# A change to a kernel

A Trainium2 kernel in raw Bass. Each change is traced through the code before it is run; then its result is given, and at the end why.

## The inputs

From the reference program:

~~~python
D_MODEL = 1024
BATCH = 1
SEQ = 512
DEPTH = 2
MEM_LEN = 256
N_MIXERS = 2
X_HEADS = 4
X_HEAD_DIM = 64
X_WIDTH = X_HEADS * X_HEAD_DIM
MIX_WIDTH = D_MODEL - X_WIDTH
M_HEADS = 4
M_HEAD_DIM = MIX_WIDTH // M_HEADS
M_CHUNK = 64
CONV_W = 4
D_HEADS = 6
D_HEAD_DIM = MIX_WIDTH // (2 * D_HEADS)
Q_BLOCK = 128
ROPE_THETA = 10000.0
FFN_HIDDEN = ((-(-8 * D_MODEL // 3)) + 255) // 256 * 256
A_IN = 4 * MIX_WIDTH + 2 * M_HEADS + X_WIDTH
B_IN = 3 * MIX_WIDTH + X_WIDTH
N_A = (DEPTH + 1) // 2
N_B = DEPTH // 2
kernel_name = "hybrid_mlstm_diffattn_memxattn"
_drawn_inputs = setup_inputs
def setup_inputs(seed: int = 0) -> dict:
    key = jax.random.key(seed)
    ks = jax.random.split(key, 32)
    f32 = jnp.float32
    nrm = lambda k, shape, s: jax.random.normal(k, shape, f32) * s
    gain = lambda k, shape: 1.0 + 0.02 * jax.random.normal(k, shape, f32)
    x = jax.random.normal(ks[0], (BATCH, SEQ, D_MODEL), f32)
    mem = jax.random.normal(ks[1], (BATCH, MEM_LEN, D_MODEL), f32)
    offset = jax.random.randint(ks[2], (BATCH, 1), 0, 1024, dtype=jnp.int32)
    positions = offset + jnp.arange(SEQ, dtype=jnp.int32)[None, :]
    i_bias = 0.1 * jax.random.normal(ks[22], (N_A, M_HEADS), f32)
    f_bias = jnp.linspace(3.0, 6.0, M_HEADS, dtype=f32)[None, :] + 0.1 * jax.random.normal(ks[23], (N_A, M_HEADS), f32)
    return {
        "x": x,
        "mem": mem,
        "positions": positions,
        "norm1": gain(ks[3], (DEPTH, D_MODEL)),
        "w_out": nrm(ks[4], (DEPTH, D_MODEL, D_MODEL), D_MODEL ** -0.5),
        "xq_norm": gain(ks[5], (DEPTH, X_HEAD_DIM)),
        "xk_norm": gain(ks[6], (DEPTH, X_HEAD_DIM)),
        "mem_norm": gain(ks[7], (DEPTH, D_MODEL)),
        "w_mem_kv": nrm(ks[8], (DEPTH, D_MODEL, 2 * X_WIDTH), D_MODEL ** -0.5),
        "norm2": gain(ks[9], (DEPTH, D_MODEL)),
        "w_gate_up": nrm(ks[10], (DEPTH, D_MODEL, 2 * FFN_HIDDEN), D_MODEL ** -0.5),
        "w_down": nrm(ks[11], (DEPTH, FFN_HIDDEN, D_MODEL), FFN_HIDDEN ** -0.5),
        "a_w_in": nrm(ks[12], (N_A, D_MODEL, A_IN), D_MODEL ** -0.5),
        "a_conv_w": nrm(ks[13], (N_A, CONV_W, 2 * MIX_WIDTH), CONV_W ** -0.5),
        "a_conv_b": nrm(ks[14], (N_A, 2 * MIX_WIDTH), 0.02),
        "a_gate_b": jnp.concatenate([i_bias, f_bias], axis=-1),
        "a_head_norm": gain(ks[15], (N_A, M_HEADS, M_HEAD_DIM)),
        "b_w_in": nrm(ks[16], (N_B, D_MODEL, B_IN), D_MODEL ** -0.5),
        "b_q_norm": gain(ks[17], (N_B, D_HEAD_DIM)),
        "b_k_norm": gain(ks[18], (N_B, D_HEAD_DIM)),
        "b_lambda": nrm(ks[19], (N_B, 4, D_HEAD_DIM), 0.1),
        "b_subln": gain(ks[20], (N_B, 2 * D_HEAD_DIM)),
    }
def setup_inputs(seed=0):
    import zlib
    import numpy as np
    out = dict(_drawn_inputs(seed))
    spreads = {}
    factors = {'xq_norm': 8.0,
     'xk_norm': 8.0,
     'mem_norm': 8.0,
     'norm2': 2.951,
     'a_conv_b': 7.073,
     'a_head_norm': 4.744,
     'b_q_norm': 8.0,
     'b_k_norm': 8.0,
     'b_subln': 6.802}
    for name, (base, spread) in spreads.items():
        noise = np.random.default_rng([zlib.crc32(name.encode()), seed]).standard_normal(out[name].shape)
        drawn = base * np.exp(spread * noise) if base else spread * noise
        out[name] = __import__('jax').numpy.asarray(drawn.astype(out[name].dtype))
    for name, factor in factors.items():
        out[name] = (out[name] * factor).astype(out[name].dtype)
    return out
~~~

## The kernel

This version passes the check below. Parts that the changes do not touch are left out, as marked.

~~~python
import math
from contextlib import ExitStack
import concourse.bass as bass
import numpy as np
from concourse import mybir
F32 = mybir.dt.float32
F32R = mybir.dt.float32r
I32 = mybir.dt.int32
ALU = mybir.AluOpType
ACT = mybir.ActivationFunctionType
AX = mybir.AxisListType
P = 128
D = 1024
SEQ = 512
MEM = 256
KD = D // P
# ... lines 17 to 21 left out
MH = 4
# ... lines 23 to 33 left out
LAMBDA_INIT = 0.8 - 0.6 * math.exp(-0.3 * 1)
# ... lines 35 to 39 left out
C_ID, C_BD, C_ROT, C_NEG, C_BIG, C_SEL, C_GSEL, C_INV = 0, 128, 256, 384, 512, 640, 640 + MH * P, 640 + MH * P + 8
N_CON = C_INV + 1
def constants():
    c = np.zeros((P, N_CON), np.float32)
    r = np.arange(P)
    c[:, C_ID:C_ID + P] = np.eye(P)
    c[:, C_BD:C_BD + P] = r[:, None] // 64 == r[None, :] // 64
    rot = np.zeros((P, P), np.float32)
# ... lines 48 to 50 left out
    c[:, C_NEG:C_NEG + P] = np.where(r[None, :] > r[:, None], -1e30, 0.0)
    c[:, C_BIG:C_BIG + P] = np.where(r[None, :] < r[:, None], 1e30, 0.0)
# ... lines 53 to 56 left out
    inv = np.power(np.float32(10000.0), -np.arange(32, dtype=np.float32) * np.float32(2.0) / np.float32(64))
    c[:, C_INV] = inv[r % 32]
# ... lines 59 to 66 left out
SEG = [(0, 8), (8, 8), (16, 6)]
N_FFN = 2 * HC + KD * len(SEG)
T_FFN = [T_OUT[0] + KD, 0]
T_B = T_FFN[0] + N_FFN
T_XB = T_B + 3 * MC
T_OUT[1] = T_XB + 2
T_FFN[1] = T_OUT[1] + KD
N_TILES = T_FFN[1] + N_FFN
def seg_base(layer, s):
    return T_FFN[layer] + sum(2 * n + KD for _, n in SEG[:s])
def tile_k(n):
    for layer in range(2):
        for s, (_, nh) in enumerate(SEG):
            down = seg_base(layer, s) + 2 * nh
            if down <= n < down + KD:
                return nh
    return 8
def hybrid_trunk(nc, x, mem, positions, w_out, w_mem_kv, w_gate_up, w_down, a_w_in, a_gate_b, b_w_in,
                 b_lambda, prm_rows, con, out):
    ctx = ExitStack()
    with ctx:
        def sb(name, shape, dt=F32, scope=ctx):
            return scope.enter_context(nc.sbuf_tensor(name, shape, dt))
# ... lines 90 to 92 left out
        xT = sb("xT", [P, KD, SEQ])
        Hh = sb("Hh", [P, KD, SEQ], F32R)
        Hl = sb("Hl", [P, KD, SEQ], F32R)
# ... lines 96 to 100 left out
        cn = sb("cn", [P, N_CON])
# ... lines 102 to 106 left out
        hpi = sb("hpi", [P, 1])
# ... lines 108 to 114 left out
        ident = cn[:, C_ID:C_ID + P]
        bdiag = cn[:, C_BD:C_BD + P]
        rotm = cn[:, C_ROT:C_ROT + P]
        half_sel = bdiag[:, 0:P:64]
        neg_mask = cn[:, C_NEG:C_NEG + P]
        big_mask = cn[:, C_BIG:C_BIG + P]
        tmp = [sb(f"tmp{i}", [P, 516]) for i in range(8)]
# ... lines 122 to 125 left out
        mT = sb("mT", [P, KD, MEM], scope=s0)
        msq = sb("msq", [P, KD, MEM], scope=s0)
# ... lines 128 to 149 left out
        QKP = sb("QKP", [P, 2, 2, SEQ], scope=sB)
# ... lines 151 to 155 left out
        QT = sb("QT", [P, 2, SEQ], scope=sB)
        QR = sb("QR", [P, 2, SEQ], scope=sB)
        cosT = sb("cosT", [P, SEQ], scope=sB)
        sinT = sb("sinT", [P, SEQ], scope=sB)
# ... lines 160 to 162 left out
        posi = sb("posi", [P, SEQ], I32, scope=sB)
# ... lines 164 to 177 left out
        dense_done = sem("dense_done")
        dense_free = sem("dense_free")
# ... lines 180 to 255 left out
        pos_in = sem("pos_in")
# ... lines 257 to 261 left out
        ang = sem("ang")
        trig = sem("trig")
# ... lines 264 to 271 left out
        bqt = sem("bqt")
# ... lines 273 to 310 left out
        t512 = [t[:, 0:SEQ] for t in tmp]
        X_SQ = [[t512[0], t512[2]], [t512[0], t512[1]]]
        X_P = [[slots(flat(QK[:, 6:10]), MEM), slots(flat(V[:])[:, 0:2048], MEM)],
               [slots(flat(PB[:])[:, 0:2048], MEM), slots(flat(QT[:]), MEM) + slots(flat(QR[:]), MEM)]]
# ... lines 315 to 318 left out
        X_NM, X_RS, X_RQ = [nmA, nmX], [rsA, rsX], [rqA, rqB]
        block = ctx.enter_context(nc.Block())
        @block.sync
        def _(sp):
# ... lines 323 to 348 left out
            for layer in range(2):
                if layer == 1:
                    for c in range(MC):
                        for j in range(3):
                            n = T_B + 3 * c + j
                            load(n, n % RAW, wview(bw, 0, 8, j * MIX + c * P), 8)
                    run(T_XB, 2, bw, 0, 8, lambda j: 3 * MIX + j * P)
                run(T_OUT[layer], KD, w_out[layer], 0, 8, lambda j: j * P, 4 * P)
                for s, (h0, nh) in enumerate(SEG):
# ... lines 358 to 360 left out
                    run(base + 2 * nh, KD, w_down[layer], h0 * P, nh, lambda j: j * P, 4 * P)
            ov = out[0].rearrange("(t p) n -> p t n", p=P)
            for k in range(KD):
                sp.wait_ge(ot_out, k + 1)
                sp.dma_start(ov[:, :, k * P:(k + 1) * P], o_st[:, k % 2]).then_inc(o_store[k % 2], 16)
            for j in range(2):
                sp.wait_ge(o_store[j], 16 * KD // 2)
        @block.gpsimd
        def _(pool):
            nc.gpsimd.memset(ones[:], 1.0).then_inc(set_done, 1)
            nc.gpsimd.memset(epsc[:], EPS).then_inc(set_done, 1)
            nc.gpsimd.memset(hpi[:], math.pi / 2).then_inc(set_done, 1)
            nc.gpsimd.memset(eps64[:], XH_DIM * EPS).then_inc(set_done, 1)
            for n in range(N_TILES):
# ... lines 375 to 378 left out
                nc.gpsimd.tensor_scalar(w_hi[:, sl, 0:nk], w_raw[:, raw, 0:nk], 0.0, 1.0, ALU.add,
                                        ALU.mult).then_inc(w_round, 1)
                pool.wait_ge(w_round, n + 1)
                nc.gpsimd.tensor_tensor(w_lo[:, sl, 0:nk], w_raw[:, raw, 0:nk],
                                        w_hi[:, sl, 0:nk].bitcast(F32), ALU.subtract).then_inc(w_split, 1)
        @block.scalar
        def _(act):
            link_n = [0]
            def link(ins):
                link_n[0] += 1
                ins.then_inc(ach, 1)
                act.wait_ge(ach, link_n[0])
            act.dma_start(cn[:], con).then_inc(con_in, 16)
# ... lines 392 to 405 left out
            def mem_hi(l):
                for k in range(KD):
                    nc.scalar.activation(flat(Ah[:, 4 * l:4 * l + 4])[:, k * MEM:(k + 1) * MEM],
                                         mT[:, k], ACT.Copy,
                                         scale=gcol[:, R_MN + 8 * l + k:R_MN + 8 * l + k + 1]).then_inc(mhi, 1)
# ... lines 411 to 413 left out
            nc.scalar.activation(rm[:], PS[:, 3, 0:MEM], ACT.Sqrt, scale=1.0 / D, bias=epsc[:]).then_inc(mstd_done, 1)
# ... lines 415 to 418 left out
            def x_chunk(k, grow):
# ... lines 420 to 423 left out
                nc.scalar.activation(tmp[6 + n % 2][:, 0:SEQ], xT[:, k], ACT.Square).then_inc(xsq, 1)
                nc.scalar.activation(Hh[:, k], xT[:, k], ACT.Copy,
                                     scale=gcol[:, grow + k:grow + k + 1]).then_inc(h_hi, 1)
            def x_std(i):
                act.wait_ge(ss_done, i + 1)
                nc.scalar.activation(rinv[:], PS[:, SS_BANK], ACT.Sqrt, scale=1.0 / D, bias=epsc[:]).then_inc(std_done, 1)
# ... lines 430 to 439 left out
            act.wait_ge(dense_free, 2)
            nc.scalar.activation(kvs[:], flat(kv[:, 0, 0:2]), ACT.Square).then_inc(ksq, 1)
            x_std(0)
            for l in range(2):
                if l == 1:
                    act.wait_ge(dense_free, 6)
# ... lines 446 to 448 left out
                nc.scalar.activation(kvs[:], PS[:, 4 + l], ACT.Sqrt, scale=1.0 / XH_DIM, bias=epsc[:]).then_inc(kstd, 1)
# ... lines 450 to 452 left out
            link(nc.scalar.activation(tmp[0][0:MH, 0:SEQ], PS[0:MH, 3], ACT.Identity, bias=gb[:, 1:2]))
            link(nc.scalar.activation(tmp[1][0:MH, 0:SEQ], tmp[0][0:MH, 0:SEQ], ACT.Abs))
            link(nc.scalar.activation(tmp[1][0:MH, 0:SEQ], tmp[1][0:MH, 0:SEQ], ACT.Exp, scale=-1.0))
            nc.scalar.activation(tmp[1][0:MH, 0:SEQ], tmp[1][0:MH, 0:SEQ], ACT.Ln, bias=1.0).then_inc(lnf_done, 1)
# ... lines 457 to 460 left out
            nc.scalar.activation(emT[:], amT[:, 1], ACT.Exp, scale=-1.0).then_inc(em_done, 1)
# ... lines 462 to 467 left out
            def head_weights(h):
# ... lines 469 to 471 left out
                for s in range(NT):
                    a = amT[:, 0, s, h:h + 1]
                    nc.scalar.activation(WT[:, W_OFF[s]:W_OFF[s] + P], tmp[1][:, s * P:(s + 1) * P], ACT.Exp,
                                         scale=-1.0, bias=a).then_inc(wt_ready, 1)
                    if s < NT - 1:
                        nc.scalar.activation(WT[:, W_OFF[s] + P:W_OFF[s] + SEQ - s * P], PS[:, 4, (s + 1) * P:SEQ],
                                             ACT.Exp, scale=-1.0, bias=a).then_inc(wt_ready, 1)
# ... lines 479 to 488 left out
            def head_high(h):
                act.wait_ge(hrec, h + 1)
                for t in range(2, NT):
                    nc.scalar.activation(t512[4][:, (t - 2) * MHD:(t - 1) * MHD], PS[:, 5, (t - 2) * VW:(t - 2) * VW + MHD],
                                         ACT.Copy, scale=rcA[:, 3, t:t + 1]).then_inc(hn_high, 1)
            def cross_sq(l, c):
                act.wait_ge(dense_free, (T_XA, T_XB)[l] + c + 1)
                nc.scalar.activation(X_SQ[l][c], (xqA, xqB)[l][:, c], ACT.Square).then_inc(xq_sq, 1)
            def cross_std(l):
                act.wait_ge(xq_ss, l + 1)
                nc.scalar.activation(X_RQ[l][:], PS[:, XSS_BANK[l], 0:16].rearrange("p (a t h) -> p a t h", a=2, t=NT),
                                     ACT.Sqrt, bias=eps64[:]).then_inc(xq_std, 1)
            def out_gate(c0, c1):
                act.wait_ge(dense_free, T_O + c1)
# ... lines 503 to 506 left out
                    nc.scalar.activation(Ah[:, c], QK[:, c], ACT.Copy).then_inc(mix_hi, 1)
            for h in range(MH):
                head_weights(h)
                if h == MH - 1:
                    out_gate(0, DONE_MC)
                    mixer_hi(0, DONE_MC)
                head_num(h)
                if h == MH - 2:
                    cross_sq(0, 0)
                    cross_sq(0, 1)
                if h == MH - 1:
                    cross_std(0)
                head_std(h)
                head_high(h)
            def cross_exp(l, c):
                i = 2 * l + c
                for hd in range(2):
                    if hd == 1 and c == 1:
                        cross_p(l, 0)
                    for t in range(NT):
                        act.wait_ge(xmax, 4 * i + 2 * hd + t // 2 + 1)
                        j = 4 * hd + t
                        nc.scalar.activation(X_P[l][c][j], PS[:, X_BANK[c] + 2 * hd + t // 2, (t % 2) * MEM:(t % 2 + 1) * MEM],
                                             ACT.Exp, scale=X_RQ[l][:, c, t, hd:hd + 1],
                                             bias=X_NM[l][:, 8 * c + j:8 * c + j + 1],
                                             accum_out=X_RS[l][:, 8 * c + j:8 * c + j + 1]).then_inc(xexp, 1)
            def cross_p(l, c):
                act.wait_ge(xrec, 2 * (2 * l + c) + 2)
                for t in range(NT):
                    p = X_P[l][c][4 + t]
                    r = 8 * c + 4 + t
                    nc.scalar.activation(p, p, ACT.Copy, scale=X_RS[l][:, r:r + 1]).then_inc(xp_second, 1)
            def cross_pt(l, c):
                i = 2 * l + c
                for j in range(4):
                    act.wait_ge(xpt_done, 4 * i + j + 1)
                    nc.scalar.activation(X_PT[l][c][j], PS[:, X_BANK[c] + j], ACT.Copy).then_inc(xpt_ready, 1)
            def cross_hi(l, c):
                act.wait_ge(xo_done, 2 * l + c + 1)
                nc.scalar.activation(Ah[:, MC + c], PS[:, X_BANK[c]], ACT.Copy).then_inc(xo_hi, 1)
            cross_exp(0, 0)
            cross_exp(0, 1)
            cross_p(0, 1)
            cross_pt(0, 0)
            cross_pt(0, 1)
            cross_hi(0, 0)
            out_gate(DONE_MC, MC)
            mixer_hi(DONE_MC, MC)
            cross_hi(0, 1)
            def x_phase(grow, base):
                for k in range(KD):
                    act.wait_ge(dense_free, base + k + 1)
                    x_chunk(k, grow)
            def ffn(l):
                n0 = l * HC
                for s, (h0, nh) in enumerate(SEG):
                    base = seg_base(l, s)
                    with act.Fori(0, nh) as i:
                        act.wait_ge(dense_free, i * 2 + (base + 1))
                        nc.scalar.activation(tmp[0][:, 0:SEQ], tmp[1][:, 0:SEQ], ACT.Silu).then_inc(silu_done, 1)
# ... lines 567 to 576 stand in the diff
                act.wait_ge(dense_free, T_B + 3 * c + 2)
                if c >= 1:
                    act.wait_ge(bqr, c)
                for r in range(0, P, 32):
                    src = r + 32 if r % 64 == 0 else r - 32
                    act.dma_start(QKR[r:r + 32], QKP[src:src + 32, c % 2]).then_inc(rot_in, 16)
                if c >= 1:
                    act.wait_ge(bss, c)
                nc.scalar.activation(QS[:], QKP[:, c % 2], ACT.Square).then_inc(bsq, 1)
            def b_std(c):
                act.wait_ge(bss, c + 1)
                if c >= 1:
                    act.wait_ge(bkr, c)
                nc.scalar.activation(rqk[:], PS[:, 6, 0:16].rearrange("p (a t h) -> p a t h", a=2, t=NT), ACT.Sqrt,
                                     bias=eps64[:]).then_inc(bqk_std, 1)
            def b_ostd(c):
                act.wait_ge(bosq, NT * (c + 1))
                if c >= 1:
                    act.wait_ge(bo_norm, c)
                nc.scalar.activation(ro_all[:], roB[:], ACT.Sqrt, scale=1.0 / P, bias=epsc[:]).then_inc(bo_std, 1)
            def b_v(c):
                act.wait_ge(bvt_done, c + 1)
                if c >= 2:
                    act.wait_ge(bpv, c - 1)
                nc.scalar.activation(VB[:, c % 2], PS[:, 2].rearrange("p (t n) -> p t n", t=NT), ACT.Copy).then_inc(bv_ready, 1)
            def b_exp(c, u):
                t = NT - 1 - u
                n = 4 * c + u
                act.wait_ge(bmax, n + 1)
                if c >= 1:
                    act.wait_ge(bt_done, 4 * (c - 1) + u + 1)
                for hd in range(2):
                    j = (8 * c + 2 * u + hd) % 64
                    nc.scalar.activation(PB[:, hd, W_OFF[u]:W_OFF[u] + (t + 1) * P], PS[:, 6 - 2 * (u % 2) + hd, 0:(t + 1) * P],
                                         ACT.Exp, scale=rqk_all[:, 0, t, hd:hd + 1],
                                         bias=nmB[:, j:j + 1], accum_out=rsB[:, j:j + 1]).then_inc(bexp, 1)
            def b_at(c, u):
                t = NT - 1 - u
                act.wait_ge(bt_done, 4 * c + u + 1)
                if c >= 1 and u == 0:
                    act.wait_ge(bpv, c)
                nc.scalar.activation(ATB[:, 0:t + 1, t * P:(t + 1) * P],
                                     PS[:, 2 + u % 2, 0:(t + 1) * P].rearrange("p (a n) -> p a n", n=P),
                                     ACT.Copy).then_inc(bat_ready, 1)
            def b_osq(c):
                act.wait_ge(bpv, c + 1)
                if c >= 1:
                    act.wait_ge(bosq, NT * c)
                    act.wait_ge(bo_std, c)
                for t in range(NT):
                    nc.scalar.activation(t512[6][:, t * P:(t + 1) * P], PS[:, 4, t * P:(t + 1) * P], ACT.Square,
                                         accum_out=roB[:, t:t + 1]).then_inc(bosq, 1)
            def b_hi(c):
# ... lines 630 to 639 stand in the diff
                    b_osq(c - 1)
                    b_ostd(c - 1)
                    b_hi(c - 1)
                if c + 1 == MC:
                    cross_sq(1, 0)
                b_exp(c, 0)
                b_v(c)
                b_exp(c, 1)
                if c + 1 < MC:
                    b_sq(c + 1)
                else:
                    cross_sq(1, 1)
                b_exp(c, 2)
                b_exp(c, 3)
                for u in range(NT):
                    b_at(c, u)
            cross_std(1)
            b_osq(MC - 1)
            b_ostd(MC - 1)
            b_hi(MC - 1)
            cross_exp(1, 0)
            cross_exp(1, 1)
            cross_p(1, 1)
            cross_pt(1, 0)
            cross_pt(1, 1)
            cross_hi(1, 0)
            cross_hi(1, 1)
            x_phase(R_N2 + 8, T_OUT[1])
            x_std(3)
            ffn(1)
            for k in range(KD):
                act.wait_ge(ot_done, k + 1)
                if k >= 2:
                    act.wait_ge(o_store[k % 2], 16 * (k // 2))
                nc.scalar.activation(o_st[:, k % 2].rearrange("p t n -> p (t n)"), PS[:, 2 + k % 2], ACT.Copy).then_inc(ot_out, 1)
        @block.vector
        def _(dve):
            link_n = [0]
            def link(ins):
                link_n[0] += 1
                ins.then_inc(vch, 1)
                dve.wait_ge(vch, link_n[0])
            def col(r):
                return gcol[:, r:r + 1]
            nc.vector.memset(tmp[2][:, 0:CONV - 1], 0.0)
            nc.vector.memset(tmp[3][:, 0:CONV - 1], 0.0)
            dve.wait_ge(prm_t, 1)
            nc.vector.tensor_copy(gcol[:], PS[:, 2, 0:N_PRM]).then_inc(g_ready, 1)
            dve.wait_ge(g_ready, 1)
            link(nc.vector.tensor_tensor(gx[:, 0:2], gcol[:, R_XQ:R_XQ + 2], gcol[:, R_XK:R_XK + 2], ALU.mult))
            nc.vector.tensor_scalar(gx[:, 2:3], col(R_SL), 1.0 - LAMBDA_INIT, None, ALU.mult)
            link(nc.vector.tensor_scalar(gx[:, 4:5], col(R_BK), 8.0, None, ALU.mult))
            nc.vector.tensor_copy(gx[:, 3:4], col(R_BQ)).then_inc(gx_ready, 1)
            def mem_lo(l):
                for k in range(KD):
                    dve.wait_ge(mhi, 8 * l + k + 1)
                    lo, hi = (flat(A[:, 4 * l:4 * l + 4])[:, k * MEM:(k + 1) * MEM] for A in (Al, Ah))
                    nc.vector.scalar_tensor_tensor(lo, mT[:, k], col(R_MN + 8 * l + k), hi.bitcast(F32),
                                                   ALU.mult, ALU.subtract).then_inc(mg_ready, 1)
            mem_lo(0)
            dve.wait_ge(mstd_done, 1)
            link(nc.vector.reciprocal(rm[:], rm[:]))
            def mem_out(n):
                dve.wait_ge(dense_done, n + 1)
                nc.vector.tensor_tensor(kv[:, n // 4, n % 4], PS[:, n % 2, 0:MEM], rm[:], ALU.mult).then_inc(dense_free, 1)
            xn = [0]
            def x_chunk(k, grow):
                n = xn[0]
                xn[0] += 1
                sq = tmp[6 + n % 2][:, 0:SEQ]
# ... lines 710 to 712 left out
                else:
                    dve.wait_ge(xsq_used, n)
                    nc.vector.tensor_tensor(acc[:], acc[:], sq, ALU.add).then_inc(xsq_used, 1)
                dve.wait_ge(h_hi, n + 1)
                nc.vector.scalar_tensor_tensor(Hl[:, k], xT[:, k], col(grow + k), Hh[:, k].bitcast(F32),
                                               ALU.mult, ALU.subtract).then_inc(h_ready, 1)
            def x_rinv(i):
                dve.wait_ge(std_done, i + 1)
                link(nc.vector.reciprocal(rinv[:], rinv[:]))
# ... lines 722 to 728 left out
            link(nc.vector.tensor_tensor(lamw[:], lamv[0:1, 0:4:2], lamv[0:1, 1:4:2], ALU.mult))
            nc.vector.tensor_reduce(lame[0:1, 0:2], lamw[:], AX.X, ALU.add).then_inc(lam_s, 1)
# ... lines 731 to 735 left out
            nc.vector.scalar_tensor_tensor(lame[0:1, 0:1], lame[0:1, 2:3], LAMBDA_INIT, lame[0:1, 3:4],
                                           ALU.add, ALU.subtract).then_inc(lam_d, 1)
            def k_norm(l):
                dve.wait_ge(kstd, l + 1)
                link(nc.vector.reciprocal(kvs[:], kvs[:]))
# ... lines 741 to 743 left out
            def scaled_out(n, dst):
                dve.wait_ge(dense_done, n + 1)
                nc.vector.tensor_tensor(dst, PS[0:dst.shape[0], n % 2], rinv[0:dst.shape[0], :], ALU.mult).then_inc(dense_free, 1)
            scaled_out(T_GATE, tmp[4][0:8, 0:SEQ])
            k_norm(0)
            def conv(i, j):
                raw, n0 = tmp[2 + j], T_QK + j
                dve.wait_ge(dense_done, i * 2 + (n0 + 1))
                nc.vector.tensor_tensor(raw[:, CONV - 1:CONV - 1 + SEQ], PS[:, n0 % 2], rinv[:], ALU.mult).then_inc(dense_free, 1)
                dve.wait_ge(dense_free, i * 2 + (n0 + 1))
# ... lines 754 to 757 left out
                nc.vector.tensor_scalar(y, raw[:, 3:3 + SEQ], w(R_CW + 3 * QKC), w(R_CB), ALU.mult, ALU.add).then_inc(conv_step, 1)
                for tap in (2, 1, 0):
                    dve.wait_ge(conv_step, i * 6 + (3 * j + 3 - tap))
                    nc.vector.scalar_tensor_tensor(y, raw[:, tap:tap + SEQ], w(R_CW + tap * QKC), y, ALU.mult,
                                                   ALU.add).then_inc(conv_step if tap else conv_done, 1)
# ... lines 763 to 768 left out
            F, L = tmp[0][0:MH, 0:SEQ], tmp[1][0:MH, 0:SEQ]
            b_row, a_row = tmp[5][0:MH, 0:SEQ], tmp[6][0:MH, 0:SEQ]
            dve.wait_ge(lnf_done, 1)
            link(nc.vector.scalar_tensor_tensor(L, F, 0.0, L, ALU.min, ALU.subtract))
            link(nc.vector.memset(tmp[7][0:MH, 0:SEQ], 1.0))
            link(nc.vector.tensor_tensor_scan(b_row, tmp[7][0:MH, 0:SEQ], L, 0.0, ALU.mult, ALU.add))
            link(nc.vector.scalar_tensor_tensor(a_row, PS[0:MH, 2], gb[:, 0:1], b_row, ALU.add, ALU.subtract))
            link(nc.vector.tensor_tensor_scan(Mrow[:], a_row, a_row, 0.0, ALU.max, ALU.max))
            nc.vector.tensor_tensor(tmp[0][0:MH, 0:SEQ], Mrow[:], b_row, ALU.add).then_inc(a_ready, 1)
# ... lines 778 to 783 left out
            for c in range(MC):
                if c >= 2:
                    dve.wait_ge(vT_done, c - 1)
                scaled_out(T_V + c, tmp[4 + c % 2][:, 0:SEQ])
            def head_diag(h):
# ... lines 789 to 791 left out
                nc.vector.tensor_tensor(tmp[1][:, 0:SEQ].rearrange("p (t n) -> p t n", t=NT),
                                        PS[:, 4].rearrange("p (t n) -> p t n", t=NT),
                                        big_mask.rearrange("p (a n) -> p a n", a=1).broadcast_to([P, NT, P]),
                                        ALU.add).then_inc(dg_ready, 1)
# ... lines 796 to 802 left out
            def head_cols(h):
# ... lines 804 to 810 left out
                link(nc.vector.scalar_tensor_tensor(half, den, -1.0, emT[:, :, h].rearrange("p (a b) -> p a b", a=2),
                                                    ALU.mult, ALU.max))
                link(nc.vector.tensor_tensor(half, half, den, ALU.max))
                link(nc.vector.tensor_scalar(d, d, 2.0 ** 57, EPS ** 0.5, ALU.min, ALU.mult))
                link(nc.vector.tensor_tensor(d2, d, d, ALU.mult))
                nc.vector.scalar_tensor_tensor(arg, ss, 1.0 / MHD, d2, ALU.mult, ALU.add).then_inc(hd2, 1)
# ... lines 817 to 829 left out
            def cross_rq(l):
                dve.wait_ge(xq_std, l + 1)
                link(nc.vector.reciprocal(X_RQ[l][:], X_RQ[l][:]))
# ... lines 833 to 836 left out
                    nc.vector.tensor_tensor(QK[:, c], QK[:, c], SO[:, c], ALU.mult).then_inc(mix_t, 1)
            def mixer_lo(c0, c1):
                for c in range(c0, c1):
                    dve.wait_ge(mix_hi, c + 1)
                    nc.vector.tensor_tensor(Al[:, c], QK[:, c], Ah[:, c].bitcast(F32), ALU.subtract).then_inc(mix_lo, 1)
            for h in range(MH):
                head_diag(h)
                head_p(h)
                if h == MH - 1:
                    mixer_out(0, DONE_MC)
                scaled_out(*fill[2 * h])
                if h == MH - 1:
                    mixer_lo(0, DONE_MC)
                head_cols(h)
                if h == MH - 1:
                    scaled_out(*fill[2 * h + 1])
                    cross_rq(0)
                head_out(h)
                if h < MH - 1:
                    scaled_out(*fill[2 * h + 1])
            def cross_max(l, c, after=None):
                i = 2 * l + c
                nm = X_NM[l]
                for b in range(4):
                    hd, t0 = b // 2, 2 * (b % 2)
                    o = nm[:, 8 * c + 2 * b:8 * c + 2 * b + 2]
                    dve.wait_ge(xs_done, 4 * i + b + 1)
                    link(nc.vector.tensor_reduce(o, PS[:, X_BANK[c] + b].rearrange("p (a n) -> p a n", a=2), AX.X,
                                                 ALU.max, negate=True))
                    nc.vector.tensor_tensor(o, o, X_RQ[l][:, c, t0:t0 + 2, hd], ALU.mult).then_inc(xmax, 1)
                    if after:
                        after(b)
            def cross_p(l, c, hd):
                i = 2 * l + c
                dve.wait_ge(xexp, 8 * i + 4 * hd + 4)
                r = X_RS[l][:, 8 * c + 4 * hd:8 * c + 4 * hd + 4]
                nc.vector.reciprocal(r, r).then_inc(xrec, 1)
                if hd == 0:
                    dve.wait_ge(xrec, 2 * i + 1)
                    for t in range(NT):
                        p = X_P[l][c][t]
                        nc.vector.tensor_scalar(p, p, r[:, t:t + 1], None, ALU.mult).then_inc(xp_ready, 1)
            def cross_lo(l, c):
                dve.wait_ge(xo_hi, 2 * l + c + 1)
                nc.vector.tensor_tensor(Al[:, MC + c], PS[:, X_BANK[c]], Ah[:, MC + c].bitcast(F32),
                                        ALU.subtract).then_inc(xo_ready, 1)
            cross_max(0, 0)
            cross_p(0, 0, 0)
            cross_max(0, 1, after=lambda b: cross_p(0, 0, 1) if b == 1 else None)
            cross_p(0, 1, 0)
            cross_p(0, 1, 1)
            cross_lo(0, 0)
            mixer_out(DONE_MC, MC)
            mixer_lo(DONE_MC, MC)
            cross_lo(0, 1)
            def x_add(n, k):
                dve.wait_ge(dense_done, n + 1)
                nc.vector.tensor_tensor(xT[:, k], xT[:, k], PS[:, n % 2], ALU.add).then_inc(dense_free, 1)
            def x_phase(base, grow):
# ... lines 896 to 901 stand in the diff
                    base = seg_base(l, s)
                    f0 = n0 + h0
                    with dve.Fori(0, nh) as i:
                        dve.wait_ge(dense_done, i * 2 + (base + 1))
                        nc.vector.tensor_tensor(tmp[1][:, 0:SEQ], PS[:, base % 2], rinv[:], ALU.mult).then_inc(dense_free, 1)
                        dve.wait_ge(dense_done, i * 2 + (base + 2))
                        nc.vector.tensor_tensor(tmp[2][:, 0:SEQ], PS[:, (base + 1) % 2], rinv[:], ALU.mult).then_inc(dense_free, 1)
                        dve.wait_ge(dense_free, i * 2 + (base + 2))
                        dve.wait_ge(silu_done, i + (f0 + 1))
                        nc.vector.tensor_tensor(tmp[3][:, 0:SEQ], tmp[0][:, 0:SEQ], tmp[2][:, 0:SEQ], ALU.mult).then_inc(gu_ready, 1)
                        dve.wait_ge(f_hi, i + (f0 + 1))
                        one = tmp[3][:, 0:SEQ].rearrange("p (a n) -> p a n", a=1)
# ... lines 914 to 920 stand in the diff
                                xk_ = xT[:, bass.ds(i * 2 + j, 1)]
                                b = (down + j) % 2
                                nc.vector.tensor_tensor(xk_, xk_, PS[:, b:b + 1], ALU.add).then_inc(dense_free, 1)
                    elif grow is not None:
                        x_phase(down, grow)
                    else:
                        for k in range(KD):
                            x_add(down + k, k)
            x_phase(T_OUT[0], R_N2)
            x_rinv(1)
            ffn(0, R_N1 + 8)
# ... lines 932 to 950 stand in the diff
                for i in range(2):
                    nc.vector.scalar_tensor_tensor(QT[:, i], q2[:, i], gx[:, 3 + i:4 + i], cosT[:], ALU.mult, ALU.mult).then_inc(bqt, 1)
                dve.wait_ge(rot_in, 64 * (c + 1))
                for i in range(2):
                    nc.vector.scalar_tensor_tensor(QR[:, i], QKR[:, i], grot[:, i:i + 1], sinT[:], ALU.mult, ALU.mult).then_inc(bqt, 1)
                dve.wait_ge(bqt, 4 * c + 4)
                nc.vector.tensor_tensor(QR[:], QR[:], QT[:], ALU.add).then_inc(bqr, 1)
            def b_norm(c):
                dve.wait_ge(bqk_std, c + 1)
                link(nc.vector.reciprocal(rqk_all[:], rqk[:]))
                nc.vector.tensor_copy(t512[4].rearrange("p (t h n) -> p (t h) n", t=NT, h=2),
                                      rqk_all[:, 1].rearrange("p t (h a) -> p (t h) a", a=1).broadcast_to([P, 2 * NT, 64])).then_inc(bn_ready, 1)
            def b_onorm(c):
                dve.wait_ge(bo_std, c + 1)
                link(nc.vector.reciprocal(ro_all[:], ro_all[:]))
                nc.vector.tensor_tensor(t512[5].rearrange("p (t n) -> p t n", t=NT), PS[:, 4].rearrange("p (t n) -> p t n", t=NT),
                                        ro_all[:].rearrange("p (t a) -> p t a", a=1).broadcast_to([P, NT, P]),
                                        ALU.mult).then_inc(bo_norm, 1)
            def b_knorm(c):
                dve.wait_ge(bk_bc, c + 1)
                dve.wait_ge(bqr, c + 1)
                nc.vector.tensor_tensor(QR[:, 1], QR[:, 1], PS[:, 7], ALU.mult).then_inc(bkr, 1)
            def b_max(c, u):
                t, b = NT - 1 - u, 6 - 2 * (u % 2)
                n = 4 * c + u
                dve.wait_ge(bs_done, n + 1)
                dg = PS[:, b:b + 2, t * P:(t + 1) * P]
                link(nc.vector.tensor_tensor(dg, dg, neg_mask.rearrange("p (a n) -> p a n", a=1).broadcast_to([P, 2, P]), ALU.add))
                j = (8 * c + 2 * u) % 64
                link(nc.vector.tensor_reduce(nmB[:, j:j + 2], PS[:, b:b + 2, 0:(t + 1) * P], AX.X, ALU.max, negate=True))
                nc.vector.tensor_tensor(nmB[:, j:j + 2], nmB[:, j:j + 2], rqk_all[:, 0, t], ALU.mult).then_inc(bmax, 1)
            def b_prob(c, u):
                t = NT - 1 - u
                n = 4 * c + u
                j = (8 * c + 2 * u) % 64
                w = slice(W_OFF[u], W_OFF[u] + (t + 1) * P)
                dve.wait_ge(bexp, 2 * n + 2)
                link(nc.vector.reciprocal(rsB[:, j:j + 2], rsB[:, j:j + 2]))
                link(nc.vector.tensor_scalar(PB[:, 1, w], PB[:, 1, w], rsB[:, j + 1:j + 2], lam[:], ALU.mult, ALU.mult))
                nc.vector.scalar_tensor_tensor(PB[:, 0, w], PB[:, 0, w], rsB[:, j:j + 1], PB[:, 1, w], ALU.mult,
                                               ALU.subtract).then_inc(ba_ready, 1)
            def b_lo(c):
                dve.wait_ge(bmix_hi, c + 1)
                nc.vector.scalar_tensor_tensor(Al[:, c], PS[:, 5], gx[:, 2:3], Ah[:, c].bitcast(F32), ALU.mult,
                                               ALU.subtract).then_inc(bmix_lo, 1)
            for c in range(MC):
                n = T_B + 3 * (c + 1)
                last = c + 1 == MC
                if c == 0:
                    dve.wait_ge(trig, 2)
                b_rope(c)
                b_norm(c)
                if c >= 1:
                    b_onorm(c - 1)
                scaled_out(n, xqB[:, 0] if last else QKP[:, (c + 1) % 2, 0])
                b_knorm(c)
                if c >= 1:
                    b_lo(c - 1)
                b_max(c, 0)
                scaled_out(n + 1, xqB[:, 1] if last else QKP[:, (c + 1) % 2, 1])
                b_max(c, 1)
                b_prob(c, 0)
                b_max(c, 2)
                b_prob(c, 1)
                b_max(c, 3)
                b_prob(c, 2)
                b_prob(c, 3)
                if not last:
                    if c >= 1:
                        dve.wait_ge(bvt_done, c)
                    scaled_out(n + 2, t512[2 + (c + 1) % 2])
            cross_rq(1)
            b_onorm(MC - 1)
            cross_max(1, 0, after=lambda b: b_lo(MC - 1) if b == 1 else None)
            cross_p(1, 0, 0)
            cross_max(1, 1, after=lambda b: cross_p(1, 0, 1) if b == 1 else None)
            cross_p(1, 1, 0)
            cross_p(1, 1, 1)
            cross_lo(1, 0)
            cross_lo(1, 1)
            x_phase(T_OUT[1], R_N2 + 8)
            x_rinv(3)
            ffn(1, None)
        @block.tensor
        def _(pe):
            def mm(out_, a, b, start=True, stop=True):
                return nc.tensor.matmul(out_, a, b, start=start, stop=stop)
            pe.wait_ge(con_in, 16)
            pe.wait_ge(prm_in, 16)
            nc.tensor.transpose(PS[:, 2, 0:N_PRM], prm[0:N_PRM, :], ident[0:N_PRM, 0:N_PRM]).then_inc(prm_t, 1)
            pe.wait_ge(mem_in, 16)
            def tr_group(g, blocks):
                if g >= 4:
                    pe.wait_ge(tr_free, g - 3)
                for j, b in enumerate(blocks):
                    last = nc.tensor.transpose(PS[:, 4 + g % 4, j * P:(j + 1) * P], b, ident)
                last.then_inc(tr_done, 1)
            for g in range(4):
                tr_group(g, [m_st[:, t, (2 * g + a) * P:(2 * g + a + 1) * P] for a in range(2) for t in range(MT_TILES)])
            def tile(i, n0, hi, lo, nk=8, step=2, ready=None, n=SEQ, after=None):
                sl = n0 % SPLIT
                pe.wait_ge(w_split, i * step + (n0 + 1))
                if not (isinstance(i, int) and n0 + step * i < 2):
                    pe.wait_ge(dense_free, i * step + (n0 - 1))
                for k in range(nk):
                    if ready:
                        for s_, v_ in ready(k):
                            pe.wait_ge(s_, v_)
                    for j, (w, a) in enumerate(((w_hi, hi), (w_hi, lo), (w_lo, hi))):
                        last = mm(PS[:, sl, 0:n], w[:, sl, k], a(k), start=(k == 0 and j == 0), stop=(k == nk - 1 and j == 2))
                    if k == nk - 1:
                        last.then_inc(dense_done, 1)
                    if after:
                        after(k)
# ... lines 1065 to 1068 left out
            def m_tile(n):
                l = n // 4
                def part(A):
                    return lambda k: A[:, 4 * l:4 * l + 4].rearrange("p a n -> p (a n)")[:, k * MEM:(k + 1) * MEM]
                tile(0, n, part(Ah), part(Al), n=MEM, ready=(lambda k: [(mg_ready, 8 * l + k + 1)]) if n % 4 == 0 else None)
            pe.wait_ge(set_done, 4)
            for k in range(KD):
                pe.wait_ge(msq_done, k // 2 + 1)
                last = mm(PS[:, 3, 0:MEM], ones[:], msq[:, k], start=k == 0, stop=k == KD - 1)
# ... lines 1078 to 1091 left out
            def k_ss(l):
# ... lines 1093 to 1095 left out
                pe.wait_ge(dense_free, 4 * l + 4)
# ... lines 1097 to 1103 left out
            def x_ss(i):
                pe.wait_ge(xsq_used, KD * (i + 1))
# ... lines 1106 to 1116 left out
            pe.wait_ge(dense_free, T_GATE + 1)
            pe.wait_ge(lam_d, 2)
            mm(PS[0:MH, 2], cn[0:8, C_GSEL:C_GSEL + MH], tmp[4][0:8, 0:SEQ])
            mm(PS[0:MH, 3], cn[0:8, C_GSEL + MH:C_GSEL + 2 * MH], tmp[4][0:8, 0:SEQ]).then_inc(gsel_done, 1)
# ... lines 1121 to 1124 left out
            for i, row in enumerate((tmp[6], tmp[0])):
# ... lines 1126 to 1129 left out
            def v_tr(c):
                pe.wait_ge(dense_free, T_V + c + 1)
                if c >= 2:
                    pe.wait_ge(v_ready, V_DONE[c - 2])
                for t in range(NT):
                    last = nc.tensor.transpose(PS[:, 4 + c % 2, t * P:(t + 1) * P], tmp[4 + c % 2][:, t * P:(t + 1) * P], ident)
# ... lines 1136 to 1141 left out
            def head_scores(h):
# ... lines 1143 to 1150 left out
                mm(PS[:, 4], cn[0:MH, C_SEL + h * P:C_SEL + (h + 1) * P], Mrow[:]).then_inc(mbc_done, 1)
# ... lines 1152 to 1183 left out
            def cross_ss(l, c, t):
                if t == 0:
                    pe.wait_ge(xq_sq, 2 * l + c + 1)
                if c == 0 and t == 0:
                    if l == 0:
                        pe.wait_ge(p_ready, NT * (MH - 1) + 1)
                    else:
                        pe.wait_ge(dense_free, T_OUT[1])
# ... lines 1192 to 1196 left out
            for h in range(MH):
# ... lines 1198 to 1201 left out
                def in_second(k):
                    if k >= KD - NT:
                        head_turn(h, k - (KD - NT))
# ... lines 1205 to 1235 left out
            pe.wait_ge(dense_free, T_OUT[0])
# ... lines 1237 to 1247 left out
            def out_proj(l, ready):
                a_tile(T_OUT[l], ready=ready)
                a_tile(T_OUT[l] + 1)
                with pe.Fori(1, KD // 2) as i:
# ... lines 1252 to 1255 left out
            def out_t(k, t):
                if t == 0:
                    pe.wait_ge(dense_free, seg_base(1, 2) + 2 * SEG[2][1] + k + 1)
# ... lines 1259 to 1263 left out
            def ffn(l):
                n0 = l * HC
                for s, (h0, nh) in enumerate(SEG):
                    base = seg_base(l, s)
                    if s == 0:
                        h_tile(base, ready=lambda k: [(h_ready, KD * (2 * l + 1) + k + 1)])
# ... lines 1270 to 1274 left out
                    down = base + 2 * nh
                    a_tile(down, nk=nh, ready=lambda k: [(f_ready, n0 + h0 + k + 1)])
                    a_tile(down + 1, nk=nh)
                    if l == 1 and s == len(SEG) - 1:
                        for j in range(2, KD):
                            a_tile(down + j, nk=nh, after=lambda k: out_t(j - 2, k - 1) if 1 <= k <= NT else None)
                        break
                    with pe.Fori(1, KD // 2) as i:
                        a_tile(down, i, nk=nh)
                        a_tile(down + 1, i, nk=nh)
            ffn(0)
            h_tile(T_B, ready=lambda k: [(h_ready, 2 * KD + k + 1)])
            x_ss(2)
            h_tile(T_B + 1)
            h_tile(T_B + 2)
# ... lines 1290 to 1310 left out
            def b_vt(c, t):
                if t == 0:
                    pe.wait_ge(dense_free, T_B + 3 * c + 3)
# ... lines 1314 to 1318 left out
            def b_s(c, u):
# ... lines 1320 to 1326 left out
                for hd in range(2):
                    r = 64 * hd
                    last = mm(PS[:, b + hd, 0:(t + 1) * P], QR[r:r + 64, 0, t * P:(t + 1) * P], QR[r:r + 64, 1, 0:(t + 1) * P])
# ... lines 1330 to 1346 left out
            for c in range(MC):
                n = T_B + 3 * (c + 1)
# ... lines 1349 to 1407 left out
            for k in range(KD - 2, KD):
                for t in range(NT):
                    out_t(k, t)
_INS = ['x', 'mem', 'positions', 'w_out', 'w_mem_kv', 'w_gate_up', 'w_down', 'a_w_in', 'a_gate_b', 'b_w_in',
# ... lines 1412 to 1414 left out
_OUTS = [((1, SEQ, D), 'float32')]
# ... lines 1416 to 1437 left out
~~~

## The check

Each version is built for the chip and then run in the instruction-level simulator with its race detector on. The run must end, and the outputs must be finite and agree with the reference within bounds. A version can fail by a data race, a semaphore race, a deadlock, NaN or inf, wrong values, a read of memory that it has not written, or a refusal by the build. The simulator fills memory that was never written with NaN and refuses most reads of bytes that still belong to an earlier tile. The race detector takes semaphore waits and drains, with what follows from them, as order. Queue order serves between TensorE's matmuls and transposes, except in the row-tile case below; on another engine it does not order a compute instruction's write after an earlier compute instruction's read, whatever the distance. It also counts as data races, when nothing orders them, two engines on one PSUM bank and 32-partition quadrant, reads included; two matmuls from different row tiles of one tiling mode into one bank and quadrant; and two Pool instructions in which different Q7 cores both read or both write the same 16 partitions, the cores being counted from each operand's start partition. A wait on an engine's compute instruction covers its earlier compute instructions. Most reads of SBUF or PSUM bytes last written under another tensor's name are refused, padding included.

## Change 1, to the kernel above

~~~diff
--- before.py
+++ after.py
@@ -567,10 +567,15 @@
                         act.wait_ge(gu_ready, i + (n0 + h0 + 1))
                         nc.scalar.activation(Ah[:, bass.ds(i, 1)], tmp[3][:, 0:SEQ].rearrange("p (a n) -> p a n", a=1),
                                              ACT.Copy).then_inc(f_hi, 1)
+                    if l == 0 and s == 1:
+                        act.wait_ge(ang, 1)
+                        nc.scalar.activation(sinT[:], QT[:, 0], ACT.Sin).then_inc(trig, 1)
+                        link(nc.scalar.activation(cosT[:], QT[:, 0], ACT.Abs))
+                        nc.scalar.activation(cosT[:], cosT[:], ACT.Sin, scale=-1.0, bias=hpi[:]).then_inc(trig, 1)
             x_phase(R_N2, T_OUT[0])
             x_std(1)
+            act.dma_start(posi[:], positions.broadcast_to([P, SEQ])).then_inc(pos_in, 16)
             ffn(0)
-            act.dma_start(posi[:], positions.broadcast_to([P, SEQ])).then_inc(pos_in, 16)
             x_phase(R_N1 + 8, seg_base(0, 2) + 2 * SEG[2][1])
             x_std(2)
             def b_sq(c):
@@ -630,10 +635,6 @@
                 act.wait_ge(bo_turn, c + 1)
                 nc.scalar.activation(Ah[:, c], PS[:, 5], ACT.Copy, scale=gx[:, 2:3]).then_inc(bmix_hi, 1)
             b_sq(0)
-            act.wait_ge(ang, 1)
-            nc.scalar.activation(sinT[:], QT[:, 0], ACT.Sin).then_inc(trig, 1)
-            link(nc.scalar.activation(cosT[:], QT[:, 0], ACT.Abs))
-            nc.scalar.activation(cosT[:], cosT[:], ACT.Sin, scale=-1.0, bias=hpi[:]).then_inc(trig, 1)
             for c in range(MC):
                 b_std(c)
                 if c >= 1:
@@ -896,6 +897,25 @@
                 for k in range(KD):
                     x_add(base + k, k)
                     x_chunk(k, grow)
+            C1 = 6.28125
+            C2 = float(np.float32(int((2 * math.pi - C1) * 2 ** 22) / 2 ** 22))
+            C3 = 2 * math.pi - C1 - C2
+            MAGIC = 1.5 * 2 ** 23
+            pf, an, kk = QR[:, 0], QR[:, 1], QT[:, 1]
+            def angle_step(k):
+                if k == 0:
+                    dve.wait_ge(pos_in, 16)
+                    link(nc.vector.tensor_copy(pf, posi[:]))
+                elif k == 1:
+                    link(nc.vector.tensor_scalar(an, pf, cn[:, C_INV:C_INV + 1], None, ALU.mult))
+                elif k == 2:
+                    link(nc.vector.tensor_scalar(kk, an, 1.0 / (2 * math.pi), MAGIC, ALU.mult, ALU.add))
+                elif k == 3:
+                    link(nc.vector.tensor_scalar(kk, kk, MAGIC, None, ALU.subtract))
+                elif k < 7:
+                    link(nc.vector.scalar_tensor_tensor(an, kk, -(C1, C2, C3)[k - 4], an, ALU.mult, ALU.add))
+                else:
+                    nc.vector.tensor_scalar(QT[:, 0], an, 3.1415925, -3.1415925, ALU.min, ALU.max).then_inc(ang, 1)
             def ffn(l, grow):
                 n0 = l * HC
                 for s, (h0, nh) in enumerate(SEG):
@@ -914,7 +934,11 @@
                         nc.vector.tensor_tensor(Al[:, bass.ds(i, 1)], one, Ah[:, bass.ds(i, 1)].bitcast(F32),
                                                 ALU.subtract).then_inc(f_ready, 1)
                     down = base + 2 * nh
-                    if s + 1 < len(SEG):
+                    if l == 0 and s == 0:
+                        for k in range(KD):
+                            x_add(down + k, k)
+                            angle_step(k)
+                    elif s + 1 < len(SEG):
                         with dve.Fori(0, KD // 2) as i:
                             for j in range(2):
                                 dve.wait_ge(dense_done, i * 2 + (down + j + 1))
@@ -932,19 +956,6 @@
             x_rinv(2)
             scaled_out(T_B, QKP[:, 0, 0])
             scaled_out(T_B + 1, QKP[:, 0, 1])
-            C1 = 6.28125
-            C2 = float(np.float32(int((2 * math.pi - C1) * 2 ** 22) / 2 ** 22))
-            C3 = 2 * math.pi - C1 - C2
-            MAGIC = 1.5 * 2 ** 23
-            pf, an, kk = QR[:, 0], QR[:, 1], QT[:, 1]
-            dve.wait_ge(pos_in, 16)
-            link(nc.vector.tensor_copy(pf, posi[:]))
-            link(nc.vector.tensor_scalar(an, pf, cn[:, C_INV:C_INV + 1], None, ALU.mult))
-            link(nc.vector.tensor_scalar(kk, an, 1.0 / (2 * math.pi), MAGIC, ALU.mult, ALU.add))
-            link(nc.vector.tensor_scalar(kk, kk, MAGIC, None, ALU.subtract))
-            for part in (C1, C2, C3):
-                link(nc.vector.scalar_tensor_tensor(an, kk, -part, an, ALU.mult, ALU.add))
-            nc.vector.tensor_scalar(QT[:, 0], an, 3.1415925, -3.1415925, ALU.min, ALU.max).then_inc(ang, 1)
             scaled_out(T_B + 2, tmp[2][:, 0:SEQ])
             def b_rope(c):
                 q2 = QKP[:, c % 2]
~~~

### Trace

1. Hunks in order.
 - ACT `ffn`: after the segment 1 loop of layer 0, `wait_ge(ang, 1)`, then the writes of `sinT` and `cosT`, `trig` +2, one `ach` link.
 - ACT: the `posi` DMA (`pos_in` +16) moves from after `ffn(0)` to before it.
 - ACT: the same trigonometry block leaves its place after `b_sq(0)`.
 - DVE: `angle_step(k)` is defined over `QR`, `QT`, `posi`, `cn`, with `vch` and `ang`.
 - DVE `ffn`: the layer 0, segment 0 down loop becomes eight Python trips of `x_add` plus `angle_step`.
 - DVE: the angle block between `scaled_out(T_B + 1, ...)` and `scaled_out(T_B + 2, ...)` is removed, seven links with it.

2. Could the earlier `posi` DMA land on live bytes of the previous scope? ACT issues it after `x_std(1)`, which waits `ss_done` 2. PE reaches that sum after `xsq_used` 16, and DVE reaches 16 after the layer 0 mixer, cross attention and output projection. Apart from the moved angle and trigonometry steps, the printed FFN uses tensors such as `tmp`, `Ah`, `Al`, `Hh`, `Hl`, `xT`, `rinv` and `PS`, none of them declared with `scope=sB`. The full scope layout is left out, and no printed FFN access conflicts. The DMA itself has its reader guarded by `dve.wait_ge(pos_in, 16)`.

3. Is the angle arithmetic unchanged? k=0 copies `posi` to `QR[:, 0]`. k=1 writes `an`; k=2 and k=3 round `kk`. k=4, 5, 6 take C1, C2, C3, since the minus applies after the subscript. k=7 clamps into `QT[:, 0]` and raises `ang`. Steps 0 to 6 each wait on their own link, so every read of `pf`, `an` and `kk` is ordered. The `vch` counter advances in Python order, outside any `Fori`. All operands are SBUF on DVE, and `cn` was loaded under `con_in`, which PE waited for long before. The values agree with the removed block.

4. Does unrolling the down pass disturb counts? The old loop waited `dense_done` at `down + 2i + j + 1`, read bank `(down + j) % 2` and raised `dense_free` once per tile. `x_add(down + k, k)` does the same for k=0, a middle k=4 (`down + 5`, bank `down % 2`) and k=7 (`down + 8`). PE still sees eight increments.

5. Can the ACT block hang? It waits `ang` 1 after the segment 1 loop. DVE raises `ang` at k=7 of segment 0's down pass, before its own segment 1 loop. The DMA feeding `pos_in` precedes ACT's `ffn(0)`. There is no cycle. `sinT` reads `QT[:, 0]` after `ang`; `Abs` into `cosT` is linked before the in-place `Sin`. `hpi` comes from a Pool memset under `set_done`, for which PE waited 4. Closed by those waits.

6. Are later overwrites of `QT` and `QR` ordered after the angle reads? `b_rope(0)` writes them after `dve.wait_ge(trig, 2)`. ACT raises `trig` after reading `QT[:, 0]`, and ACT had waited `ang`, which covers DVE's last read of `an`. Those write-after-read pairs stay ordered.

7. What else hung on the removed lines? `scaled_out(T_B, QKP[:, 0, 0])` and `scaled_out(T_B + 1, QKP[:, 0, 1])` are DVE writes. `b_rope(0)` reads both: `nc.vector.scalar_tensor_tensor(QT[:, i], q2[:, i], ...)` with `q2 = QKP[:, 0]`. In the old order, seven `vch` links stood after those writes, and each wait covered the earlier DVE instructions. Separately, `trig` came after `b_sq(0)`, which starts with `act.wait_ge(dense_free, T_B + 3 * c + 2)`, or `T_B + 2` for c=0. Both covers are gone: the links moved to segment 0, and `trig` reaches 2 during `ffn(0)`, before either `QKP` write.

8. Does a remaining wait order them? After the `QKP` writes DVE executes `scaled_out(T_B + 2, ...)`, whose wait is `dense_done >= T_B + 3`. PE's tile `T_B + 2` begins with `dense_free >= n0 - 1 = T_B + 1`. That count is the completion of `scaled_out(T_B)`, so `QKP[:, 0, 0]` is covered and i=0 reads safely. The completion of `scaled_out(T_B + 1)` brings `dense_free` to `T_B + 2`, which this tile does not await. `x_ss(2)` stands before tile `T_B + 1` and cannot cover it either.

9. Is there a wait inside `b_rope` before i=1? The hunk ends at `q2 = QKP[:, c % 2]`, old line 950, and the listing resumes with `for i in range(2)`. `dve.wait_ge(rot_in, 64 * (c + 1))`, which would cover it through ACT's `dense_free` wait, comes only after both `QT` instructions. The `trig` wait is already met. So `QKP[:, 0, 1]` is written by DVE and read by DVE with no semaphore between. The Trainium skill's Vector engine page warns that the DRAIN does not make a same-engine read-after-write safe and that a semaphore is needed, although it also reports that one intervening DVE op removed the stale read. Here two instructions intervene, so on silicon the value may well be right. The checker's stated sources of order are waits and drains, and neither exists here.

10. Do later trips share this? For c=0 to 4, `scaled_out(n + 1, QKP[:, (c + 1) % 2, 1])` is followed by the links in `b_max(c, 1)` and `b_prob`, so the next `b_rope` is covered. For c=0, `tmp[2]` is written after FFN waits on `f_hi`, which cover DVE's earlier reads of it. Only the first trip is exposed.

11. Weighing: scope reuse, counts, arithmetic and progress hold on the printed lines. The exposed pair is the DVE write of `QKP[:, 0, 1]` against its read at i=1 in `b_rope(0)`. It lacks order on every schedule, so a data race report is the forecast. The residual doubt is whether the detector credits the Vector queue for a read after a write at this distance.

Verdict before the run: it fails with a data race (chance of passing: 14 in 100).

### Result

The version failed with a data race.

~~~text
RaceCondition: Single-core race (core 0)
READ(QKP) without proper synchronization with prior op WRITE(QKP) which is DVE instruction #408, but this READ is only synchronized with DVE instructions through #407.
Prior Instruction I-3596 : DVE TensorTensor wait:S[dense_done]>=113 out=[dt.float32@QKP_set+512:[[2048, 128], [1, 512]]] in=[dt.float32@PS_set:[[4096, 128], [1, 512]], dt.float32@rinv_set:[[512, 128], [1, 512]]] op=AluOpType.mult  update:S[dense_free]++1
Current Instruction I-3601 : DVE TensorScalarPtr out=[dt.float32@QT_set+512:[[1024, 128], [1, 512]]] in=[dt.float32@QKP_set+512:[[2048, 128], [1, 512]], dt.float32@gx_set+4:[[5, 128], [1, 1]], dt.float32@cosT_set:[[512, 128], [1, 512]]] op0=AluOpType.mult reverse0=False op1=AluOpType.mult reverse1=False apply_transpose=False is_tensor_scalar_addr=False is_scalar_tensor_tensor=True is_tensor_tensor_scan=False negate_second_output=False  update:S[bqt]++1
~~~

## Trying a fix

Steps 7 to 9 found it: I-3596, DVE #408, waiting dense_done 113, is scaled_out(T_B + 1); I-3601 is b_rope(0)'s i=1 read. Cover ends at #407, scaled_out(T_B). A DVE wait on dense_free T_B + 3 beside trig covers every tile write.

~~~diff
--- before.py
+++ after.py
@@ -1010,4 +1010,5 @@
                 if c == 0:
                     dve.wait_ge(trig, 2)
+                    dve.wait_ge(dense_free, T_B + 3)
                 b_rope(c)
                 b_norm(c)
~~~

At c=0 exactly T_B + 3 tiles have been freed, so the wait counts both QKP writes and the tmp[2] write, and can be met before b_rope(0). The next dense_free increment comes from scaled_out(n), after the wait, so no semaphore race or cycle arises. Angle work stays in ffn(0). What remains is a second lost cover on left-out PE or Vector lines, which the first report would have hidden. Chance of passing: 90 in 100.

The patched version passed the check.

The pass confirms that the missing wait was the only fault the check finds; the patched version was not run on a chip. The added wait cures the fault and keeps the whole change. It orders slightly more than needed: `b_rope(0)` now also waits for `scaled_out(T_B + 2, ...)`. By the same counts, a wait for `T_B + 2` just before that `scaled_out` would be enough; that form was not run.

## Why change 1 failed

The rule comes from the check text: only waits and drains, with what follows from them, order a DVE read after a DVE write. Before the change, seven `link` waits after the `QKP` writes supplied that order.

On a chip (not run) harm is unlikely: the Vector engine page measured stale reads between consecutive ops and found one intervening DVE op removes them, and here two intervene. That is a measurement, not a guarantee.

The trace in hindsight. Steps 7 to 9 decided it, and they hold: the covers that left with the removed block, the tile wait that stops one increment short, and the `rot_in` wait that comes too late. Step 2 rested on left-out lines for the scope layout; the patched version keeps the earlier `posi` DMA and passed, so the check raised nothing there. The failing run also settles the doubt in step 11: the detector gives the Vector queue no credit for this read after a write, even with two instructions between. Step 9's remark that the value may well be right on silicon was not tested.

To carry over. When linked steps or a semaphore's increments move earlier in a DVE stream, list the reads and writes that their waits used to cover. Check that each later access that conflicts with one of them is still ordered after it, by a drain or by a wait, direct or through another engine, that reaches the earlier access's increment or a later one, not the one before it.
